# MoE expert stream: wide and narrow experts interleaved chunk by chunk, with re-timed gathers, one-hots, accumulators and early weight loads

A Trainium2 kernel in Tile, reviewed for correctness before it was run.

## The reference

~~~python
import jax
import jax.numpy as jnp
from jax import lax
import numpy as np
D_MODEL = 1024
BATCH = 1
SEQ = 256
DEPTH = 2
EPS = 1e-6
MLA_HEADS = 8
MLA_Q_LORA = 256
MLA_KV_LORA = 128
MLA_NOPE = 128
MLA_ROPE = 64
MLA_V = 128
MLA_QK = MLA_NOPE + MLA_ROPE
MLA_IN = MLA_Q_LORA + MLA_KV_LORA + MLA_ROPE
ROPE_THETA = 10000.0
Q_BLOCK = 128
MLSTM_HEADS = 8
MLSTM_V = D_MODEL // MLSTM_HEADS
MLSTM_QK = MLSTM_V // 2
MLSTM_QK_TOT = MLSTM_HEADS * MLSTM_QK
MLSTM_V_TOT = MLSTM_HEADS * MLSTM_V
MLSTM_IN = 2 * MLSTM_QK_TOT + MLSTM_V_TOT + D_MODEL + 2 * MLSTM_HEADS
MLSTM_CHUNK = 64
CONV_W = 4
GATE_CAP = 15.0
D_FF = 7 * D_MODEL // 2
N_EXPERTS = 8
TOP_K = 2
N_EVEN = (DEPTH + 1) // 2
N_ODD = DEPTH // 2
kernel_name = 'hybrid_mla_mlstm_moe_trunk'
def rmsnorm(x, g):
    xf = x.astype(jnp.float32)
    y = xf * lax.rsqrt(jnp.mean(xf * xf, axis=-1, keepdims=True) + EPS)
    return (y * g.astype(jnp.float32)).astype(x.dtype)
def rope_tables(positions):
    inv = 1.0 / (ROPE_THETA ** (jnp.arange(0, MLA_ROPE, 2, dtype=jnp.float32) / MLA_ROPE))
    ang = positions.astype(jnp.float32)[..., None] * inv
    return jnp.cos(ang), jnp.sin(ang)
def apply_rope(t, cos, sin):
    tf = t.astype(jnp.float32)
    t1, t2 = jnp.split(tf, 2, axis=-1)
    return jnp.concatenate([t1 * cos - t2 * sin, t1 * sin + t2 * cos], axis=-1).astype(t.dtype)
def causal_block_attention(q, k, v):
    B, S, H, DQ = q.shape
    DV = v.shape[-1]
    nb = S // Q_BLOCK
    scale = DQ ** -0.5
    kf = k.astype(jnp.float32)
    vf = v.astype(jnp.float32)
    qb = q.astype(jnp.float32).reshape(B, nb, Q_BLOCK, H, DQ).transpose(1, 0, 2, 3, 4)
    starts = jnp.arange(nb, dtype=jnp.int32) * Q_BLOCK
    kpos = jnp.arange(S, dtype=jnp.int32)
    def one_block(args):
        q_blk, start = args
        s = jnp.einsum('bqhd,bkhd->bhqk', q_blk, kf) * scale
        qpos = start + jnp.arange(Q_BLOCK, dtype=jnp.int32)
        s = jnp.where(kpos[None, :] <= qpos[:, None], s, -jnp.inf)
        p = jax.nn.softmax(s, axis=-1)
        return jnp.einsum('bhqk,bkhd->bqhd', p, vf)
    out = lax.map(one_block, (qb, starts))
    return out.transpose(1, 0, 2, 3, 4).reshape(B, S, H, DV)
def mla_mixer(xn, cos, sin, w_in, q_norm, w_qb, kv_norm, w_kvb, w_out):
    B, S, _ = xn.shape
    proj = xn @ w_in
    c_q = proj[..., :MLA_Q_LORA]
    c_kv = proj[..., MLA_Q_LORA:MLA_Q_LORA + MLA_KV_LORA]
    k_rope = proj[..., MLA_Q_LORA + MLA_KV_LORA:]
    q = (rmsnorm(c_q, q_norm) @ w_qb).reshape(B, S, MLA_HEADS, MLA_QK)
    kv = (rmsnorm(c_kv, kv_norm) @ w_kvb).reshape(B, S, MLA_HEADS, MLA_NOPE + MLA_V)
    q_rot = apply_rope(q[..., MLA_NOPE:], cos[:, :, None, :], sin[:, :, None, :])
    k_rot = apply_rope(k_rope, cos, sin)[:, :, None, :]
    qh = jnp.concatenate([q[..., :MLA_NOPE], q_rot], axis=-1)
    kh = jnp.concatenate([kv[..., :MLA_NOPE], jnp.broadcast_to(k_rot, (B, S, MLA_HEADS, MLA_ROPE))], axis=-1)
    vh = kv[..., MLA_NOPE:]
    o = causal_block_attention(qh, kh, vh)
    return o.reshape(B, S, MLA_HEADS * MLA_V).astype(xn.dtype) @ w_out
def mlstm_chunkwise(q, k, v, i_pre, log_f):
    B, S, H, DK = q.shape
    DV = v.shape[-1]
    L = MLSTM_CHUNK
    NC = S // L
    f32 = jnp.float32
    q = q.astype(f32).transpose(0, 2, 1, 3).reshape(B, H, NC, L, DK) * (DK ** -0.5)
    k = k.astype(f32).transpose(0, 2, 1, 3).reshape(B, H, NC, L, DK)
    v = v.astype(f32).transpose(0, 2, 1, 3).reshape(B, H, NC, L, DV)
    ig = i_pre.astype(f32).transpose(0, 2, 1).reshape(B, H, NC, L)
    lf = log_f.astype(f32).transpose(0, 2, 1).reshape(B, H, NC, L)
    b = jnp.cumsum(lf, axis=-1)
    b_last = b[..., -1]
    a = b_last[..., None] - b + ig
    m_loc = jnp.max(a, axis=-1)
    w = jnp.exp(a - m_loc[..., None])
    c_loc = jnp.einsum('bhcl,bhcld,bhcle->bhcde', w, k, v)
    n_loc = jnp.einsum('bhcl,bhcld->bhcd', w, k)
    def step(carry, inp):
        c, n, m = carry
        cl, nl, ml, bl = inp
        m_new = jnp.maximum(bl + m, ml)
        s_prev = jnp.exp(bl + m - m_new)
        s_loc = jnp.exp(ml - m_new)
        c_new = s_prev[..., None, None] * c + s_loc[..., None, None] * cl
        n_new = s_prev[..., None] * n + s_loc[..., None] * nl
        return (c_new, n_new, m_new), (c, n, m)
    init = (jnp.zeros((B, H, DK, DV), f32), jnp.zeros((B, H, DK), f32), jnp.zeros((B, H), f32))
    xs = (c_loc.transpose(2, 0, 1, 3, 4), n_loc.transpose(2, 0, 1, 3), m_loc.transpose(2, 0, 1), b_last.transpose(2, 0, 1))
    _, (c_prev, n_prev, m_prev) = lax.scan(step, init, xs)
    c_prev = c_prev.transpose(1, 2, 0, 3, 4)
    n_prev = n_prev.transpose(1, 2, 0, 3)
    m_prev = m_prev.transpose(1, 2, 0)
    causal = jnp.tril(jnp.ones((L, L), dtype=bool))
    d = jnp.where(causal, b[..., :, None] - b[..., None, :] + ig[..., None, :], -jnp.inf)
    inter = b + m_prev[..., None]
    m_t = jnp.maximum(inter, jnp.max(d, axis=-1))
    wts = jnp.exp(d - m_t[..., None]) * jnp.einsum('bhctd,bhcsd->bhcts', q, k)
    s_inter = jnp.exp(inter - m_t)
    num = jnp.einsum('bhcts,bhcse->bhcte', wts, v) + s_inter[..., None] * jnp.einsum('bhctd,bhcde->bhcte', q, c_prev)
    den = jnp.sum(wts, axis=-1) + s_inter * jnp.einsum('bhctd,bhcd->bhct', q, n_prev)
    h = num / jnp.maximum(jnp.abs(den), jnp.exp(-m_t))[..., None]
    return h.reshape(B, H, S, DV).transpose(0, 2, 1, 3)
def mlstm_mixer(xn, w_in, conv_w, conv_b, gate_b, head_norm, w_out):
    B, S, _ = xn.shape
    proj = xn @ w_in
    o1 = 2 * MLSTM_QK_TOT
    o2 = o1 + MLSTM_V_TOT
    o3 = o2 + D_MODEL
    qk_raw = proj[..., :o1]
    v = proj[..., o1:o2]
    o_pre = proj[..., o2:o3]
    g_pre = proj[..., o3:]
    qk = lax.conv_general_dilated(qk_raw, conv_w[:, None, :], window_strides=(1,), padding=[(CONV_W - 1, 0)],
                                  dimension_numbers=('NWC', 'WIO', 'NWC'), feature_group_count=o1)
    qk = jax.nn.silu(qk + conv_b)
    q = qk[..., :MLSTM_QK_TOT].reshape(B, S, MLSTM_HEADS, MLSTM_QK)
    k = qk[..., MLSTM_QK_TOT:].reshape(B, S, MLSTM_HEADS, MLSTM_QK)
    gates = g_pre.astype(jnp.float32) + gate_b.astype(jnp.float32)
    gates = GATE_CAP * jnp.tanh(gates / GATE_CAP)
    i_pre = gates[..., :MLSTM_HEADS]
    log_f = jax.nn.log_sigmoid(gates[..., MLSTM_HEADS:])
    h = mlstm_chunkwise(q, k, v.reshape(B, S, MLSTM_HEADS, MLSTM_V), i_pre, log_f)
    h = rmsnorm(h, head_norm.reshape(MLSTM_HEADS, MLSTM_V)).reshape(B, S, MLSTM_V_TOT)
    y = jax.nn.sigmoid(o_pre.astype(jnp.float32)) * h
    return y.astype(xn.dtype) @ w_out
def swiglu(h, wg, wu, wd):
    return (jax.nn.silu(h @ wg) * (h @ wu)) @ wd
def moe_swiglu(h, router, wg, wu, wd):
    logits = (h @ router).astype(jnp.float32)
    top_v, top_i = lax.top_k(logits, TOP_K)
    gates = jax.nn.softmax(top_v, axis=-1)
    combine = jnp.sum(jax.nn.one_hot(top_i, N_EXPERTS, dtype=jnp.float32) * gates[..., None], axis=-2)
    y = jnp.zeros(h.shape, jnp.float32)
    for e in range(N_EXPERTS):
        y = y + combine[..., e:e + 1] * swiglu(h, wg[e], wu[e], wd[e]).astype(jnp.float32)
    return y.astype(h.dtype)
def setup_inputs(seed: int = 0) -> dict:
    key = jax.random.key(seed)
    ks = jax.random.split(key, 32)
    f32 = jnp.float32
    def nrm(k, shape, scale):
        return jax.random.normal(k, shape, f32) * scale
    x = nrm(ks[0], (BATCH, SEQ, D_MODEL), 1.0)
    offs = jax.random.randint(ks[1], (BATCH, 1), 0, 1024, dtype=jnp.int32)
    positions = offs + jnp.arange(SEQ, dtype=jnp.int32)[None, :]
    norm_mix = 1.0 + nrm(ks[2], (DEPTH, D_MODEL), 0.02)
    norm_ffn = 1.0 + nrm(ks[3], (DEPTH, D_MODEL), 0.02)
    final_norm = 1.0 + nrm(ks[4], (D_MODEL,), 0.02)
    mla_w_in = nrm(ks[5], (N_EVEN, D_MODEL, MLA_IN), D_MODEL ** -0.5)
    mla_q_norm = 1.0 + nrm(ks[6], (N_EVEN, MLA_Q_LORA), 0.02)
    mla_w_qb = nrm(ks[7], (N_EVEN, MLA_Q_LORA, MLA_HEADS * MLA_QK), MLA_Q_LORA ** -0.5)
    mla_kv_norm = 1.0 + nrm(ks[8], (N_EVEN, MLA_KV_LORA), 0.02)
    mla_w_kvb = nrm(ks[9], (N_EVEN, MLA_KV_LORA, MLA_HEADS * (MLA_NOPE + MLA_V)), MLA_KV_LORA ** -0.5)
    mla_w_out = nrm(ks[10], (N_EVEN, MLA_HEADS * MLA_V, D_MODEL), (MLA_HEADS * MLA_V) ** -0.5)
    mlstm_w_in = nrm(ks[11], (N_ODD, D_MODEL, MLSTM_IN), D_MODEL ** -0.5)
    mlstm_conv_w = nrm(ks[12], (N_ODD, CONV_W, 2 * MLSTM_QK_TOT), CONV_W ** -0.5)
    mlstm_conv_b = nrm(ks[13], (N_ODD, 2 * MLSTM_QK_TOT), 0.02)
    i_bias = nrm(ks[14], (N_ODD, MLSTM_HEADS), 0.1)
    f_bias = jnp.linspace(3.0, 6.0, MLSTM_HEADS, dtype=f32)[None, :] + nrm(ks[15], (N_ODD, MLSTM_HEADS), 0.1)
    mlstm_gate_b = jnp.concatenate([i_bias, f_bias], axis=-1)
    mlstm_head_norm = 1.0 + nrm(ks[16], (N_ODD, MLSTM_V_TOT), 0.02)
    mlstm_w_out = nrm(ks[17], (N_ODD, MLSTM_V_TOT, D_MODEL), MLSTM_V_TOT ** -0.5)
    ffn_w_gate = nrm(ks[18], (N_EVEN, D_MODEL, D_FF), D_MODEL ** -0.5)
    ffn_w_up = nrm(ks[19], (N_EVEN, D_MODEL, D_FF), D_MODEL ** -0.5)
    ffn_w_down = nrm(ks[20], (N_EVEN, D_FF, D_MODEL), D_FF ** -0.5)
    moe_router = nrm(ks[21], (N_ODD, D_MODEL, N_EXPERTS), D_MODEL ** -0.5)
    moe_w_gate = nrm(ks[22], (N_ODD, N_EXPERTS, D_MODEL, D_FF), D_MODEL ** -0.5)
    moe_w_up = nrm(ks[23], (N_ODD, N_EXPERTS, D_MODEL, D_FF), D_MODEL ** -0.5)
    moe_w_down = nrm(ks[24], (N_ODD, N_EXPERTS, D_FF, D_MODEL), D_FF ** -0.5)
    return {'x': x, 'positions': positions, 'norm_mix': norm_mix, 'norm_ffn': norm_ffn, 'final_norm': final_norm,
            'mla_w_in': mla_w_in, 'mla_q_norm': mla_q_norm, 'mla_w_qb': mla_w_qb, 'mla_kv_norm': mla_kv_norm,
            'mla_w_kvb': mla_w_kvb, 'mla_w_out': mla_w_out, 'mlstm_w_in': mlstm_w_in, 'mlstm_conv_w': mlstm_conv_w,
            'mlstm_conv_b': mlstm_conv_b, 'mlstm_gate_b': mlstm_gate_b, 'mlstm_head_norm': mlstm_head_norm,
            'mlstm_w_out': mlstm_w_out, 'ffn_w_gate': ffn_w_gate, 'ffn_w_up': ffn_w_up, 'ffn_w_down': ffn_w_down,
            'moe_router': moe_router, 'moe_w_gate': moe_w_gate, 'moe_w_up': moe_w_up, 'moe_w_down': moe_w_down}
def reference(x, positions, norm_mix, norm_ffn, final_norm, mla_w_in, mla_q_norm, mla_w_qb, mla_kv_norm,
              mla_w_kvb, mla_w_out, mlstm_w_in, mlstm_conv_w, mlstm_conv_b, mlstm_gate_b, mlstm_head_norm,
              mlstm_w_out, ffn_w_gate, ffn_w_up, ffn_w_down, moe_router, moe_w_gate, moe_w_up, moe_w_down):
    cos, sin = rope_tables(positions)
    for layer in range(DEPTH):
        j = layer // 2
        h = rmsnorm(x, norm_mix[layer])
        if layer % 2 == 0:
            y = mla_mixer(h, cos, sin, mla_w_in[j], mla_q_norm[j], mla_w_qb[j], mla_kv_norm[j], mla_w_kvb[j], mla_w_out[j])
        else:
            y = mlstm_mixer(h, mlstm_w_in[j], mlstm_conv_w[j], mlstm_conv_b[j], mlstm_gate_b[j], mlstm_head_norm[j], mlstm_w_out[j])
        x = x + y.astype(x.dtype)
        h = rmsnorm(x, norm_ffn[layer])
        if layer % 2 == 0:
            y = swiglu(h, ffn_w_gate[j], ffn_w_up[j], ffn_w_down[j])
        else:
            y = moe_swiglu(h, moe_router[j], moe_w_gate[j], moe_w_up[j], moe_w_down[j])
        x = x + y.astype(x.dtype)
    return rmsnorm(x, final_norm)
_drawn_inputs = setup_inputs
def setup_inputs(seed=0):
    import zlib
    import numpy as np
    out = dict(_drawn_inputs(seed))
    spreads = {}
    factors = {'final_norm': 8.216,
     'mla_q_norm': 3.637,
     'mla_kv_norm': 3.295,
     'mlstm_head_norm': 11.102,
     'norm_ffn': 3.403,
     'mlstm_conv_b': 2.94}
    for name, (base, spread) in spreads.items():
        noise = np.random.default_rng([zlib.crc32(name.encode()), seed]).standard_normal(out[name].shape)
        drawn = base * np.exp(spread * noise) if base else spread * noise
        out[name] = jnp.asarray(drawn.astype(out[name].dtype))
    for name, factor in factors.items():
        out[name] = (out[name] * factor).astype(out[name].dtype)
    return out
~~~

## The kernel before

This version passed the check below.

Parts that the change does not touch are left out, as marked.

~~~python
from contextlib import ExitStack
from functools import partial
import numpy as np
import concourse.bass as bass
import concourse.tile as tile
from concourse import mybir
from concourse.masks import make_identity
from concourse._compat import with_exitstack
F32 = mybir.dt.float32
F32R = mybir.dt.float32r
BF16 = mybir.dt.bfloat16
I32 = mybir.dt.int32
AF = mybir.ActivationFunctionType
OP = mybir.AluOpType
AX = mybir.AxisListType
P = 128
S = 256
NT = S // P
D = 1024
KB = D // P
EPS = 1e-6
HEADS = 8
Q_LORA, KV_LORA, NOPE, ROPE, VD = 256, 128, 128, 64, 128
QK = NOPE + ROPE
MLA_IN = Q_LORA + KV_LORA + ROPE
DFF = 3584
NCH = DFF // 512
NE = 8
MASKED = -1e30
SHIFT = 1000.0
TWO_PI = 6.283185307179586
NB_RAW = 10
NB_HI = 4
NB_LO = 4
AHEAD = 3
PUT_OFF = "put off"
LAST = 10
T_LAG = 2
T_LAST = 1
EARLY = (0, 2, 0), (0, 2, 1), (0, 1, 1), (0, 3, 0)
WIDE = (True, False, True, False, True, False, True, False)
N = 64
def _ranks():
    wide, narrow = [iter(r) for r in (range(sum(WIDE)), range(sum(WIDE), len(WIDE)))]
    return [next(wide if w else narrow) for w in WIDE]
def _parts_of_two_pi():
    parts, rest = [], TWO_PI
    for bits in (8, 8, 8):
        m, e = np.frexp(rest)
        piece = float(np.ldexp(np.floor(m * 2**bits), e - bits))
        parts.append(piece)
        rest -= piece
    parts.append(float(np.float32(rest)))
    return parts
@with_exitstack
def trunk(ctx: ExitStack, tc: tile.TileContext, out, rope_inv, x, positions, norm_mix, norm_ffn,
          final_norm, mla_w_in, mla_q_norm, mla_w_qb, mla_kv_norm, mla_w_kvb, mla_w_out, mlstm_w_in,
          mlstm_w_gates, mlstm_conv_w, mlstm_conv_b, mlstm_gate_b, mlstm_head_norm, mlstm_w_out, ffn_w_gate,
          ffn_w_up, ffn_w_down, moe_w_gate, moe_w_up, moe_w_down, router_rows):
    nc = tc.nc
    one = ctx.enter_context(tc.tile_pool(name="one", bufs=1))
    weights = ctx.enter_context(tc.tile_pool(name="weights", bufs=1))
    big = ctx.enter_context(tc.tile_pool(name="big", bufs=1))
    work = ctx.enter_context(tc.tile_pool(name="work", bufs=2))
    psum = ctx.enter_context(tc.tile_pool(name="psum", bufs=1, space=bass.MemoryType.PSUM))
# ... lines 66 to 69 left out
    def const(shape, dtype, name):
        return one.tile(shape, dtype, name=name, tag=name)
    def bigt(shape, dtype, name):
        return big.tile(shape, dtype, name=uniq(name), tag="big", bufs=6)
    SINGLE = {"junk", "oh", "slots", "act0", "act1", "hid0", "hid1"}
    SHARED = {"lat": "hid", "qr": "act", "rope_u": "ye_hi", "rope_v": "ye_lo", "pr": "act", "pT": "hid", "conv": "hid",
              "qks": "act", "y": "hid", "pack0": "hT_hi", "pack1": "hT_lo", "pack2": "ye_hi", "pos_i": "oh",
              "pos_f": "slots", "ang": "ohT", "turns": "ohT", "gt": "oh", "eq": "ohT", "raw_g": "ohT", "rg": "ohT",
              "kr": "ohT", "cx": "oh", "rows": "hT_hi", "rb": "slots", "g_rows": "oh", "nM": "ye_hi", "gr": "ohT",
              "Mr": "ohT", "oh_r": "junk"}
    turn, both = {"act": 0, "hid": 0}, [1]
    def tmp(shape, dtype, name):
# ... lines 82 to 85 left out
        return work.tile(shape, dtype, name=uniq(name), tag=tag, bufs=2 if tag not in SINGLE else 1)
    def ps(tag, shape, dtype=F32):
        return psum.tile(shape, dtype, name=uniq("ps_" + tag), tag=tag, bufs=4)
    def load(src, shape, key=None):
# ... lines 90 to 92 left out
        t = weights.tile([P, 2048], F32, name=uniq("raw"), tag="raw", bufs=NB_RAW)
# ... lines 94 to 101 left out
    chores = []
    begun = [False]
    def load_early(src, key):
        early[key] = bigt([P] + list(src.shape[1:]), F32, "early")
# ... lines 106 to 110 left out
    class Stream:
        def __init__(self):
            self.items, self.ready, self.later, self.at = [], [], [], 0
        def piece(self, src, shape, use, after=None, key=None):
            raw = []
# ... lines 116 to 124 left out
        def fill(self, upto, sub=nc.vector):
            while len(self.ready) < upto and self.at + len(self.ready) < len(self.items):
                self.ready.append(self.items[self.at + len(self.ready)][0](sub))
        def soon(self, n, f):
            self.later.append([n, f])
        def run(self):
# ... lines 131 to 143 left out
    def split(v, sub=nc.vector):
# ... lines 145 to 147 left out
        hi = weights.tile([P, 1024], F32R, name=uniq("whi"), tag="whi", bufs=NB_HI)[:, :n]
        lo = weights.tile([P, 1024], F32R, name=uniq("wlo"), tag="wlo", bufs=NB_LO)[:, :n]
# ... lines 150 to 165 left out
        return hi, lo
    def mm3(o, l, r, start, stop):
        nc.tensor.matmul(o, l[0], r[0], start=start, stop=False)
        nc.tensor.matmul(o, l[0], r[1], start=False, stop=False)
        nc.tensor.matmul(o, l[1], r[0], start=False, stop=stop)
    def mm3s(terms):
        for o, l, r, start, _ in terms:
            nc.tensor.matmul(o, l[0], r[0], start=start, stop=False)
            nc.tensor.matmul(o, l[1], r[0], start=False, stop=False)
        for o, l, r, _, stop in terms:
            nc.tensor.matmul(o, l[0], r[1], start=False, stop=stop)
    def mm2s(terms):
        for o, l, r, start, _ in terms:
            nc.tensor.matmul(o, l, r[0], start=start, stop=False)
# ... lines 180 to 187 left out
    PACKS = [("pack0", [(norm_mix[0:1].rearrange("l (b p) -> (l b) p", p=P), 8)]),
# ... lines 189 to 194 left out
    NCOL = 83
# ... lines 196 to 249 left out
    R = 32 + HEADS
# ... lines 251 to 265 left out
    def gain(i):
        return col[:, i:i + 1]
    def rsqrt_steps(ssq, scales, name):
        n = ssq.shape[1]
        v = tmp([P, n], F32, name + "_v")
# ... lines 271 to 291 left out
    def rsqrt_pool(ssq, width, name):
# ... lines 293 to 303 left out
        return y
    def rsqrt(ssq, scales, name):
        y, steps = rsqrt_steps(ssq, scales, name)
        for step in steps:
            step()
        return y
    def square_sum(src, acc):
        junk = tmp([P, 1024], BF16, "junk")[:, :int(np.prod(src.shape[1:]))]
        nc.scalar.activation(junk, src, AF.Square, accum_out=acc)
    class Turned:
# ... lines 314 to 336 left out
        def rsqrt(self, name):
            return rsqrt(self.ssq, [(0, NT, D)], name)
    def gain_split(hi, lo, t, i):
        n = t.shape[1]
        for j in range(n):
# ... lines 342 to 344 left out
        return first.ins, second.ins
    def tok(pair, k, b):
        return pair[0][:, k, b * P:(b + 1) * P], pair[1][:, k, b * P:(b + 1) * P]
    def at(pair, *idx):
        return pair[0][idx], pair[1][idx]
    def add_to_x(p, b, h):
# ... lines 351 to 353 left out
    class Out:
# ... lines 355 to 357 left out
        def weights(self, i):
            raw = load(self.w[i], [P, 2, D])
            return [split(raw[:, kk]) for kk in range(2)]
        def rows(self, i, pair, wps=None, between={}):
            wps = wps or self.weights(i)
            final = i == KB // 2 - 1
# ... lines 364 to 375 left out
    def rope(dst, src, cb, sb, n):
        H = ROPE // 2
# ... lines 378 to 625 left out
    rows_at = ctx.enter_context(tc.tile_pool(name="rows_at", bufs=1, space=bass.MemoryType.DRAM))
    gain_router = rows_at.tile([NE, D], F32, name="gain_router")
# ... lines 628 to 633 left out
    def router_pair(g):
        return gain_router[None, 2 * g:2 * g + 2].to_broadcast([P, 2, D])
    def dot(acc, a, b):
        junk = tmp([P, 1024], BF16, "junk")
        nc.vector.tensor_tensor_reduce(junk, a, b, 1.0, 0.0, OP.mult, OP.add, acc)
# ... lines 639 to 642 left out
    wo_wr = one.tile([P, KB, NE], F32, name="wo_wr", tag="sin")
# ... lines 644 to 654 left out
    class Chunk:
        def __init__(self, aT, r, nb, wg, wu, wd, c, down, before):
            self.nb, self.wd, self.c, self.down = nb, wd, c, down
            self.hid = []
# ... lines 659 to 730 left out
    wg = weights.tile([P, KB, 2, 2 * HEADS], F32R, name=uniq("whi"), tag="whi", bufs=NB_HI)
# ... lines 732 to 762 left out
    G = 2 * HEADS
# ... lines 764 to 813 left out
    def by_token(c0):
        pv = [ps("a", [P, 512]) for _ in range(NT)]
        for i in range(2):
            raw = load(mlstm_w_in[c0 // 512, i], [P, 4, 512])
            for k2 in range(2):
                wp = split(raw[:, 2 * k2:2 * k2 + 2])
                for b in range(NT):
                    for kk in range(2):
                        k = 4 * i + 2 * k2 + kk
                        mm3(pv[b], tok(aT, k, b), at(wp, slice(None), kk), k == 0, k == KB - 1)
        return pv
    wo_pair = one.tile([P, KB, 2, NE], F32R, name="wo_pair", tag="cq")
    nc.scalar.copy(wo_pair[:, :, 0], wo_wr)
    nc.vector.tensor_sub(wo_pair[:, :, 1], wo_wr, wo_pair[:, :, 0].bitcast(F32))
    vx = bigt([P, NT, HEADS, VD + 1], F32, "vx")
# ... lines 829 to 841 left out
    for h in range(HEADS):
        e = ps("b", [P, 3, P])
        ef = e.rearrange("p a c -> p (a c)")
        nc.tensor.matmul(ef, identb, masks.rearrange("p a c -> p (a c)"), start=True, stop=False)
        nc.tensor.matmul(ef, pick[:, h:h + 1].to_broadcast([R, P]), nM.rearrange("p a c -> p (a c)"),
                         start=False, stop=True)
        ex = tmp([P, 3, P], F32, "pr")
        nc.scalar.activation(ex[:, 0:2], e[:, 0:2], AF.Exp, bias=gg[:, 0, h:h + 1])
        nc.scalar.activation(ex[:, 2], e[:, 2], AF.Exp, bias=gg[:, 1, h:h + 1])
        s = ps("b", [P, 3, P])
        part = slice((h % 2) * 64, (h % 2) * 64 + 64)
        qh, kh = qk[part, h // 2], qk[part, 4 + h // 2]
        nc.tensor.matmul(s[:, 0:2], kh[:, :P], qh, start=True, stop=True)
# ... lines 855 to 859 left out
    for h in range(HEADS):
        wt = wts[h // 4][:, h % 4]
        n = ps("b", [P, NT, VD + 1])
        nc.tensor.matmul(n[:, 0], wt[:, 0], vx[:, 0, h], start=True, stop=True)
        nc.tensor.matmul(n[:, 1], wt[:, 1], vx[:, 0, h], start=True, stop=False)
        nc.tensor.matmul(n[:, 1], wt[:, 2], vx[:, 1, h], start=False, stop=True)
        dh = den[:, 2 * h:2 * h + 2]
        nc.vector.scalar_tensor_tensor(dh, n[:, :, VD], -1.0, floor[:, :, h], op0=OP.mult, op1=OP.max)
        nc.vector.tensor_tensor(dh, n[:, :, VD], dh, op=OP.max)
        for b in range(NT):
            square_sum(n[:, b, :VD], hsq[:, 2 * h + b:2 * h + b + 1])
        hm.append(wt[:, 0:2])
        nc.vector.tensor_copy(hm[h], n[:, :, :VD])
    nc.vector.reciprocal(den, den)
    nc.gpsimd.tensor_mul(hsq, hsq, den)
    nc.gpsimd.tensor_mul(hsq, hsq, den)
    r = rsqrt_pool(hsq, VD, "head")
    nc.gpsimd.tensor_mul(r, r, den)
    og = bigt([P, NT, D], F32, "og")
    for h in range(2):
        pv = by_token(2048 + h * 512)
        for b in range(NT):
            nc.scalar.activation(og[:, b, h * 512:(h + 1) * 512], pv[b], AF.Sigmoid, scale=rx[:, b:b + 1])
    for e, c, i in EARLY[:3]:
        load_early(moe_w_down[e, 2 * c + i], (e, c, i))
    x_gain = bigt([P, NT, D], F32, "x_gain")
    ssq_h = const([P, 2, NT], F32, "ssq_h")
    lg = const([P, NT, NE], F32, "lg")
    gt = tmp([P, NT, NE, NE], F32, "gt")
    eq = tmp([P, NT, NE, NE], F32, "eq")
    rank = const([P, NT, NE], F32, "rank")
    sel = const([P, NT, NE], BF16, "sel")
    slot = const([P, NT, NE], F32, "slot")
    slots = tmp([P, S], F32, "slots")
    nc.gpsimd.iota(slots, pattern=[[1, S]], base=-int(SHIFT), channel_multiplier=0,
                   allow_small_or_imprecise_dtypes=True)
    gains = []
    for h in range(2):
        gains.append(tmp([P, 512], F32, ("ye_hi", "ye_lo")[h]))
        nc.gpsimd.dma_start(gains[h], norm_ffn[1:2, h * 512:(h + 1) * 512].to_broadcast([P, 512]))
    def times_gain(b, h):
        part = slice(h * 512, (h + 1) * 512)
        nc.vector.tensor_mul(x_gain[:, b, part], xs[:, b, part], gains[h])
    def square(b, h):
        square_sum(xs[:, b, h * 512:(h + 1) * 512], ssq_h[:, h, b:b + 1])
    def compare():
        full = [P, NE, NE]
        for b in range(NT):
            other = lg[:, b][:, None, :].to_broadcast(full)
            mine = lg[:, b][:, :, None].to_broadcast(full)
            nc.vector.tensor_tensor(gt[:, b], other, mine, op=OP.is_gt)
            nc.vector.tensor_tensor(eq[:, b], other, mine, op=OP.is_equal)
            nc.vector.tensor_mul(eq[:, b], eq[:, b], earlier)
        nc.vector.tensor_add(gt, gt, eq)
        nc.vector.tensor_reduce(rank, gt, axis=AX.X, op=OP.add)
        nc.vector.tensor_scalar(sel, rank, 2.0, None, op0=OP.is_lt)
    l_rows = ps("a", [2 * NE, S])
    def logit_rows(i, pair):
        for j in range(2):
            k = 2 * i + j
            for n in range(2):
                nc.tensor.matmul(l_rows, wo_pair[:, k].rearrange("p a e -> p (a e)"), pair[n][:, j],
                                 start=k + n == 0, stop=k == KB - 1 and n == 1)
        if i < HEADS // 2 - 1:
            return
        l_sb.append(tmp([2 * NE, S], F32, "ohT"))
        nc.scalar.copy(l_sb[0], l_rows)
    l_sb, l_p, pp = [], [], []
    def logits():
# ... lines 929 to 935 left out
    def places():
        pp.append(ps("a", [P, 3, NE]))
        p = pp[0]
        nc.tensor.matmul(p[:, 0], beforeb, sel[:, 0], start=True, stop=True)
        nc.tensor.matmul(p[:, 1], onesb, sel[:, 0], start=True, stop=False)
        nc.tensor.matmul(p[:, 1], beforeb, sel[:, 1], start=False, stop=True)
        nc.tensor.matmul(p[:, 2], onesb, sel[:, 0], start=True, stop=False)
        nc.tensor.matmul(p[:, 2], onesb, sel[:, 1], start=False, stop=True)
        nc.vector.scalar_tensor_tensor(slot, sel, -SHIFT, p[:, 0:2], op0=OP.mult, op1=OP.add)
        ohs.append(one_hot(0, 0))
# ... lines 946 to 953 left out
    cnt = one.tile([P, NT, NE], F32, name="cnt", tag="lf")
    few = one.tile([P, 4, NE], F32, name="few", tag="gl")
    place = one.tile([P, NE, NE], F32, name="place", tag="cos")
    slot_at = one.tile([P, NT, NE], F32, name="slot_at", tag="nF")
    cw_at = one.tile([P, NT, NE], F32, name="cw_at", tag="floor")
    ids = one.tile([P, NE], I32, name="ids", tag="x_wr")
    twice = one.tile([P, N], F32, name="twice", tag="sin")
# ... lines 961 to 963 left out
    def two_best():
        nc.vector.tensor_scalar(is1, rank, 0.0, None, op0=OP.is_equal)
        nc.vector.tensor_scalar(is2, rank, 1.0, None, op0=OP.is_equal)
        nc.vector.tensor_reduce(top[:, 0], lg, axis=AX.X, op=OP.max)
        nc.vector.tensor_mul(tt, lg, is2)
# ... lines 969 to 972 left out
    def one_hot(e, base):
        oh = tmp([P, NT, P], F32, "oh")
        for b in range(NT):
            nc.vector.tensor_scalar(oh[:, b], slots[:, base:base + P], slot[:, b, e:e + 1], None, op0=OP.is_equal)
        return oh
    def expert_places():
        nc.vector.memset(cnt[:, 1, 0:1], SHIFT)
        full = [P, NE, NE]
        other, mine = cnt[:, 1][:, None, :].to_broadcast(full), cnt[:, 1][:, :, None].to_broadcast(full)
        more = tmp([P, 2, NE, NE], F32, "Mr")
        nc.vector.tensor_tensor(more[:, 0], other, mine, op=OP.is_gt)
        nc.vector.tensor_tensor(more[:, 1], other, mine, op=OP.is_equal)
        nc.vector.tensor_mul(more[:, 1], more[:, 1], earlier)
        nc.vector.tensor_add(more[:, 0], more[:, 0], more[:, 1])
        nc.vector.tensor_reduce(few[:, 0], more[:, 0], axis=AX.X, op=OP.add)
        nc.vector.tensor_tensor(place, by_place[:, :, None].to_broadcast(full), few[:, 0][:, None, :].to_broadcast(full),
                                op=OP.is_equal)
        nc.vector.tensor_scalar(few[:, 1], slots[:, :NE], SHIFT, None, op0=OP.add)
        nc.vector.tensor_mul(more[:, 0], place, few[:, 1][:, None, :].to_broadcast(full))
        nc.vector.tensor_reduce(few[:, 2], more[:, 0], axis=AX.X, op=OP.add)
        nc.vector.tensor_copy(ids, few[:, 2])
    def at_places(dst, src):
        full = [P, NT, NE, NE]
        each = tmp(full, F32, "Mr")
        nc.vector.tensor_tensor(each, place[:, None].to_broadcast(full), src[:, :, None].to_broadcast(full), op=OP.mult)
        nc.vector.tensor_reduce(dst, each, axis=AX.X, op=OP.add)
    def slots_at_places():
        at_places(slot_at, slot)
        nc.vector.tensor_scalar(few[:, 3], few[:, 0], sum(WIDE) - 0.5, float(P - N), op0=OP.is_ge, op1=OP.mult)
        nc.vector.tensor_add(slot, slot, few[:, 3][:, None, :].to_broadcast([P, NT, NE]))
        nc.vector.tensor_add(cnt[:, 0], cnt[:, 0], few[:, 3])
        nc.vector.tensor_reduce(most, cnt[:, 0], axis=AX.X, op=OP.max)
        nc.vector.tensor_scalar(over, most[0:1], float(P), None, op0=OP.is_gt)
    def expert_at(n):
        if n == 0:
            return 0
        if not numbers:
            numbers.extend(nc.values_load_multi_w_load_instructions(
                ids[0:1, :], engines=[nc.sync.engine], min_val=0, max_val=NE - 1,
                skip_runtime_bounds_check_because="a sum of expert numbers of which one alone is taken")[1])
        return numbers[n]
    numbers = []
    def one_hot_at(n):
        oh = tmp([P, NT, P], F32, "oh")
        m = P if WIDE[n] else N
        for b in range(NT):
            nc.vector.tensor_scalar(oh[:, b].rearrange("p (a c) -> p a c", c=m),
                                    slots[:, None, :m].to_broadcast([P, P // m, m]), slot_at[:, b, n:n + 1], None,
                                    op0=OP.is_equal)
        return oh
    def to_experts(b, h):
        times_gain(b, h)
        square(b, h)
    out_mlstm = Out(mlstm_w_out, to_experts)
    while chores:
        chores.pop(0)()
    ys = []
    for h2 in range(HEADS // 2):
        t = ps("a", [P, 2, S])
        y = tmp([P, 2, NT, VD], F32, "y")
        for j in range(2):
            h = 2 * h2 + j
            for b in range(NT):
                nc.vector.scalar_tensor_tensor(y[:, j, b], hm[h][:, b], r[:, 2 * h + b:2 * h + b + 1],
# ... lines 1037 to 1039 left out
        hi = tmp([P, 2, S], F32R, "ye_hi" if late else "hT_hi")
        lo = tmp([P, 2, S], F32R, "ye_lo" if late else "hT_lo")
        gain_split(hi, lo, t, COL_HN + 2 * h2)
        ys.append((hi, lo))
        if h2:
            logit_rows(h2 - 1, ys[h2 - 1])
        if h2 == 1:
            out_mlstm.rows(0, ys[0])
    tokens, act, hid, hT, acc, frow = {}, {}, {}, {}, {}, []
    def expert_chunk(e, c):
        for w, after in ((moe_w_gate, gated), (moe_w_up, upped)):
            p = []
            for i in range(2):
                moe.piece(lambda w=w, i=i: w[expert_at(e), c, i], [P, 4, 512], partial(inner, e, i, p),
                          partial(after, e, c, p) if i else None)
    def inner(e, i, p, j, w):
        if i + j == 0:
            p.append(ps("a", [P, 512]))
        xg = tokens[e][0]
        k = 4 * i + 2 * j
        if not WIDE[e]:
            mm2s([(p[0], xg[:, k + kk], at(w, slice(None), kk), k + kk == 0, k + kk == KB - 1) for kk in range(2)])
            return
        mm3s([(p[0], (xg[:, 0, k + kk], xg[:, 1, k + kk]), at(w, slice(None), kk), k + kk == 0, k + kk == KB - 1)
              for kk in range(2)])
    def gated(e, c, p):
        act[e, c] = tmp([P, 512], F32, "act")
        if WIDE[e]:
            nc.scalar.activation(act[e, c], p[0], AF.Silu, scale=tokens[e][2])
        else:
            nc.scalar.copy(act[e, c], p[0])
        if c == 3 and e + 1 < NE:
            oh = one_hot_at(e + 1)
            if WIDE[e + 1]:
                pair = bigt([P, 2, KB, P], F32R, "xg")
                parts, moving = (pair[:, 0], pair[:, 1]), oh
            else:
                pair = bigt([P, KB, P], F32R, "xg")
                parts = pair[:, :, :N], pair[:, :, N:]
                moving = tmp([P, NT, N], F32, "oh_r")
                for b in range(NT):
                    nc.vector.tensor_scalar(moving[:, b], oh[:, b, :N], norm[0][:, b:b + 1], None, op0=OP.mult)
            for k4 in range(2):
                moe.soon(2 + 2 * k4, partial(gather, moving, parts, k4))
            tokens[e + 1] = [pair, None, None]
            moe.soon(6, partial(of_slots, e + 1, oh))
        elif c == 3:
            frow.append(bigt([P, D], F32, "frow"))
            nc.gpsimd.dma_start(frow[0], final_norm[None, :].to_broadcast([P, D]))
    def upped(e, c, p):
        h = tmp([P, 512], F32, "hid")
        a = act.pop((e, c))
        if WIDE[e]:
            nc.vector.scalar_tensor_tensor(h, p[0], tokens[e][2], a, op0=OP.mult, op1=OP.mult)
        else:
            nc.scalar.copy(h, p[0])
        at_end = (e, c) == (NE - 1, NCH - 1)
        def then(f):
            f() if at_end else moe.soon(2, f)
        def both_parts():
            t = ps("a", [P, 2, 4, N])
            for n, src in enumerate((a, h)):
                for j in range(4):
                    nc.tensor.matmul(t[:, n, j], src[:, j * P:(j + 1) * P], twice, start=n + j == 0, stop=n + j == 4)
            pair = tmp([P, 4, P], F32R, "hT_hi")
            hid = tmp([P, 2, 4, N], F32, "hT_lo")
            hT[e, c] = pair
            def product():
                nc.scalar.activation(hid[:, 0], t[:, 0], AF.Silu)
                nc.vector.tensor_mul(hid[:, 1], t[:, 1], hid[:, 0])
                then(parts)
            def parts():
                nc.scalar.copy(pair[:, :, :N], hid[:, 1])
                nc.vector.tensor_sub(pair[:, :, N:], hid[:, 1], pair[:, :, :N].bitcast(F32))
            then(product)
        def transposed():
# ... lines 1116 to 1118 left out
            hi = tmp([P, 4, P], F32R, "hT_hi")
            lo = tmp([P, 4, P], F32R, "hT_lo")
            hT[e, c] = hi, lo
            def parts():
                nc.scalar.copy(hi, t)
                nc.vector.tensor_sub(lo, t, hi.bitcast(F32))
            then(parts)
        moe.soon(T_LAST if at_end else T_LAG, transposed if WIDE[e] else both_parts)
    def expert_down(e, c):
        for i in range(1 if (e, c) == (NE - 1, NCH - 1) else 2):
            moe.piece(lambda i=i: moe_w_down[expert_at(e), 2 * c + i], [P, 2, D], partial(outer, e, c, i),
                      partial(summed, e) if i and c == NCH - 1 else None, (e, c, i))
    def outer(e, c, i, j, w):
        k = 2 * i + j
        for h in range(2):
            if c + k == 0:
                acc[h] = ps("b", [P, 512])
        if not WIDE[e]:
            mm2s([(acc[h], hT[e, c][:, k], at(w, slice(None), slice(h * 512, h * 512 + 512)),
                   c + k == 0, c == NCH - 1 and k == 3) for h in range(2)])
            return
        mm3s([(acc[h], at(hT[e, c], slice(None), k), at(w, slice(None), slice(h * 512, h * 512 + 512)),
               c + k == 0, c == NCH - 1 and k == 3) for h in range(2)])
    def summed(e):
        ye = []
        for h in range(2):
            hi = tmp([P, 512], F32R, "ye_hi")
            nc.scalar.copy(hi, acc[h])
            ye.append([hi])
        for h in range(2):
            lo = tmp([P, 512], F32R, "ye_lo")
            nc.vector.tensor_sub(lo, acc[h], ye[h][0].bitcast(F32))
            ye[h].append(lo)
        for h in range(2):
            for b in range(NT):
                moe.soon(1 + h, partial(scatter, e, h, b, ye[h]))
    def last_down(e, c):
        tiles, ye = [], []
        def get(h, kk, sub):
            if not tiles:
                tiles.extend([tables] + [tmp([P, 512], F32, tag) for tag in ("act1", "hid1", "junk")])
                for n, t in enumerate(tiles):
                    nc.sync.dma_start(t, moe_w_down[expert_at(e), 2 * c + 1, :, n % 2, n // 2 * 512:(n // 2 + 1) * 512])
            return split(tiles[2 * h + kk], sub)
        def use(h, kk, w):
            if WIDE[e]:
                mm3(acc[h], at(hT[e, c], slice(None), 2 + kk), w, False, kk == 1)
            else:
                mm2s([(acc[h], hT[e, c][:, 2 + kk], w, False, kk == 1)])
        def half_summed(h):
            hi = tmp([P, 512], F32R if h == 0 else F32, "ye_hi")
            nc.scalar.copy(hi, acc[h])
            if h == 0:
                lo = tmp([P, 512], F32R, "ye_lo")
                nc.vector.tensor_sub(lo, acc[h], hi.bitcast(F32))
                ye.append((hi, lo))
            else:
                scattered(0, ye[0])
                scattered(1, (hi,))
        def scattered(h, ye):
            for b in range(NT):
                scatter(e, h, b, ye)
                to_final_norm(b, h)
        for h in range(2):
            for kk in range(2):
                moe.items.append((partial(get, h, kk), partial(use, h, kk), partial(half_summed, h) if kk else None))
    halves = [slice(0, 512), slice(512, 1024)]
    fin = []
    def to_final_norm(b, h):
        if not fin:
            fin.append(bigt([P, NT, D], F32, "fin"))
            fin.append([tmp([P, 2], F32, "fin_s") for _ in range(NT)])
        nc.scalar.activation(tmp([P, 512], BF16, "oh"), xs[:, b, halves[h]], AF.Square, accum_out=fin[1][b][:, h:h + 1])
        if h == 0:
            nc.gpsimd.tensor_mul(fin[0][:, b, halves[h]], xs[:, b, halves[h]], frow[0][:, halves[h]])
    def final_norm_out():
        ov = out.rearrange("o (b p) d -> p (o b) d", p=P)
        for b in range(NT):
            ssq, xg = fin[1][b], fin[0]
            both = tmp([P, 1], F32, "fin_b")
            nc.vector.tensor_add(both, ssq[:, 0:1], ssq[:, 1:2])
            r = rsqrt(both, [(0, 1, D)], "fin")
            nc.scalar.activation(xg[:, b, halves[0]], xg[:, b, halves[0]], AF.Copy, scale=r)
            nc.vector.scalar_tensor_tensor(xg[:, b, halves[1]], xs[:, b, halves[1]], r, frow[0][:, halves[1]],
                                           op0=OP.mult, op1=OP.mult)
            for part in halves:
                nc.sync.dma_start(ov[:, b, part], xg[:, b, part])
    def scatter(e, h, b, ye):
        ohT = tokens[e][1]
        p = ps("b", [P, 512])
        for n, part in enumerate(ye):
            nc.tensor.matmul(p, ohT[:, b * P:(b + 1) * P] if part.dtype == F32R else ohT[:, b * P:(b + 1) * P].bitcast(F32),
                             part, start=n == 0, stop=n == len(ye) - 1)
        xo = xs[:, b, h * 512:(h + 1) * 512]
        nc.vector.scalar_tensor_tensor(xo, p, cw_at[:, b, e:e + 1], xo, op0=OP.mult, op1=OP.add)
    moe = Stream()
    for e in range(NE):
        for c in range(NCH):
            expert_chunk(e, c)
            if e + c:
                expert_down(*((e, c - 1) if c else (e - 1, NCH - 1)))
    expert_down(NE - 1, NCH - 1)
    last_down(NE - 1, NCH - 1)
    for e, c, i in EARLY[3:]:
        load_early(moe_w_down[e, 2 * c + i], (e, c, i))
    first = out_mlstm.weights(HEADS // 2 - 3)
    region = ExitStack()
    region.enter_context(in_order())
    nearly = out_mlstm.weights(HEADS // 2 - 2)
    out_mlstm.rows(HEADS // 2 - 3, ys[-3], first, {4: partial(logit_rows, HEADS // 2 - 1, ys[-1]), 6: logits})
    last = out_mlstm.weights(HEADS // 2 - 1)
    out_mlstm.rows(HEADS // 2 - 2, ys[-2], nearly, {2: places})
    moe.fill(1)
    out_mlstm.rows(HEADS // 2 - 1, ys[-1], last, {4: partial(moe.fill, 2, PUT_OFF)})
    load_parts(0, NCH - 2, 1, [tmp([P, 512], F32, tag) for tag in ("ye_hi", "ye_lo", "ye_hi", "ye_lo")])
    moe.fill(3, PUT_OFF)
    def their_weights():
        nc.gpsimd.tensor_mul(top[:, 1], top[:, 1], norm[0])
        nc.scalar.activation(top[:, 0], top[:, 1], AF.Sigmoid, scale=-1.0)
        nc.scalar.activation(top[:, 1], top[:, 1], AF.Sigmoid)
        nc.scalar.activation(warm, top[:, 1], AF.Silu)
    def combine_weights():
# ... lines 1241 to 1244 left out
        at_places(cw_at, cw)
    def by_slot(oh, dtype):
        ohT = tmp([P, S], dtype, "ohT")
        t = ps("a", [P, S])
        for b in range(NT):
            nc.tensor.transpose(t[:, b * P:(b + 1) * P], oh[:, b], ident)
        nc.scalar.copy(ohT, t)
        return ohT
    def scales(oh):
        p = ps("a", [P, 1])
        for b in range(NT):
            nc.tensor.matmul(p, oh[:, b], norm[0][:, b:b + 1], start=b == 0, stop=b == NT - 1)
        scale = tmp([P, 1], F32, "scale")
        nc.scalar.copy(scale, p)
        return scale
    def gathered(oh, k4):
        t = ps("a", [P, 4, oh.shape[2]])
        for b in range(NT):
            for j in range(4):
                k = 4 * k4 + j
                nc.tensor.matmul(t[:, j], x_gain[:, b, k * P:(k + 1) * P], oh[:, b],
                                 start=b + j == 0, stop=b == NT - 1 and j == 3)
        return t
    def gather(oh, parts, k4):
        t = gathered(oh, k4)
        hi, lo = [part[:, 4 * k4:4 * k4 + 4] for part in parts]
        nc.scalar.copy(hi, t)
        nc.vector.tensor_sub(lo, t, hi.bitcast(F32))
    pair = bigt([P, 2, KB, P], F32R, "xg")
    tokens[0] = [pair, None, None]
    ssq = tmp([P, NT], F32, "moe_s")
    nc.vector.tensor_add(ssq, ssq_h[:, 0], ssq_h[:, 1])
    norm = [rsqrt_pool(ssq, D, "moe")]
    both[0] = 0
    turn.update(act=1, hid=1)
    load_parts(0, 1, 0, [tables] + [tmp([P, 512], F32, tag) for tag in ("act", "hid", "junk")])
    turn.update(act=0, hid=0)
    first_parts = pair[:, 0], pair[:, 1]
    gather(ohs[0], first_parts, 0)
    while put_off:
        put_off.pop(0)()
    gather(ohs[0], first_parts, 1)
    moe.fill(4)
    their_weights()
    def of_slots(e, oh):
        tokens[e][1:] = by_slot(oh, F32R), scales(oh) if WIDE[e] else None
    moe.soon(3, partial(of_slots, 0, ohs[0]))
    moe.soon(4, expert_places)
    moe.soon(5, combine_weights)
    moe.soon(9, slots_at_places)
    moe.run()
    region.close()
    final_norm_out()
    rv = nc.values_load(over[0:1, 0:1], min_val=0, max_val=1)
    xg = bigt([P, KB, P], F32, "xg")
    with tc.If(rv > 0):
        for e in range(NE):
            oh = one_hot(e, P)
            ohT, scale = by_slot(oh, F32), scales(oh)
            for k4 in range(2):
                nc.vector.tensor_copy(xg[:, 4 * k4:4 * k4 + 4], gathered(oh, k4))
            acc = [ps("b", [P, 512]) for _ in range(2)]
            for c in range(NCH):
                gu = []
                for w in (moe_w_gate[e], moe_w_up[e]):
# ... lines 1310 to 1320 left out
                for j in range(4):
                    nc.tensor.transpose(t[:, j], hid[:, j * P:(j + 1) * P], ident)
                hT = tmp([P, 4, P], F32, "hT_hi")
                nc.vector.tensor_copy(hT, t)
                for i in range(2):
                    raw = load(moe_w_down[e, 2 * c + i], [P, 2, D])
                    for h in range(2):
                        for kk in range(2):
                            j = 2 * i + kk
                            nc.tensor.matmul(acc[h], hT[:, j], raw[:, kk, h * 512:(h + 1) * 512],
                                             start=c == 0 and j == 0, stop=c == NCH - 1 and j == 3)
            for h in range(2):
                ye = tmp([P, 512], F32, "ye_hi")
                nc.scalar.copy(ye, acc[h])
                for b in range(NT):
                    p = ps("a", [P, 512])
                    nc.tensor.matmul(p, ohT[:, b * P:(b + 1) * P], ye, start=True, stop=True)
                    xo = xs[:, b, h * 512:(h + 1) * 512]
                    nc.vector.scalar_tensor_tensor(xo, p, cw[:, b, e:e + 1], xo, op0=OP.mult, op1=OP.add)
# ... lines 1340 to 1343 left out
_AS_THEY_ARE = ["x", "positions", "norm_mix", "norm_ffn", "final_norm", "mla_q_norm", "mla_w_qb", "mla_kv_norm",
# ... lines 1345 to 1363 left out
def kernel(**inputs):
    import concourse.bacc as bacc
    from concourse.bass_utils import run_bass_kernel_spmd as run
    nc = bacc.Bacc("TRN2", target_bir_lowering=False, num_devices=1)
    power = (10000.0 ** (np.arange(0, ROPE, 2) / ROPE)).astype(np.float32)
    inv = (np.float32(1.0) / power)[None, :]
    arrays = {"rope_inv_dram": np.ascontiguousarray(inv)}
    args = {"rope_inv": nc.dram_tensor("rope_inv_dram", inv.shape, F32, kind="ExternalInput").ap()}
    for name, a in _laid_out(inputs).items():
        arrays[f"{name}_dram"] = a
        args[name] = nc.dram_tensor(f"{name}_dram", a.shape, mybir.dt.from_np(a.dtype), kind="ExternalInput").ap()
    rows = np.ascontiguousarray(np.swapaxes(inputs["moe_router"][0], 0, 1))
    arrays["router_rows_dram"] = rows
    args["router_rows"] = nc.dram_tensor("router_rows_dram", rows.shape, F32, kind="ExternalInput").ap()
    args["out"] = nc.dram_tensor("out_dram", (1, S, D), F32, kind="ExternalOutput").ap()
# ... lines 1379 to 1383 left out
~~~

## The change

The change stops running the eight experts one after another. It runs them in pairs, one wide (128 slots) and one narrow (64 slots), alternating their FFN chunks so that weight traffic and matrix work are spread more evenly. `_chunks()` gives the order and `GATHERED` names the chunk at which each later expert's tokens are gathered. Each expert of a pair gets its own PSUM accumulators `acc[e, h]`, scatter moves to the "a" banks, and for every expert after expert 0 the transposed one-hot is built only near the end of the expert, with its one-hot made on GpSimd. One early-loaded weight block is dropped so that the second gathered token tile fits in the "big" slots.

~~~diff
--- before.py
+++ after.py
@@ -36,14 +36,24 @@
 PUT_OFF = "put off"
 LAST = 10
 T_LAG = 2
 T_LAST = 1
-EARLY = (0, 2, 0), (0, 2, 1), (0, 1, 1), (0, 3, 0)
+EARLY = (0, 2, 0), (0, 2, 1), (0, 1, 1)
 WIDE = (True, False, True, False, True, False, True, False)
 N = 64
 def _ranks():
     wide, narrow = [iter(r) for r in (range(sum(WIDE)), range(sum(WIDE), len(WIDE)))]
     return [next(wide if w else narrow) for w in WIDE]
+def _chunks():
+    order = []
+    for e in range(0, NE, 2):
+        first = 2 if e == 0 else 1
+        order += [(e, c) for c in range(first)]
+        for c in range(first, NCH):
+            order += [(e + 1, c - first), (e, c)]
+        order += [(e + 1, c) for c in range(NCH - first, NCH)]
+    return order
+GATHERED = {(0, 1): 1} | {(e, 3 + 2 * n): e + 2 + n for e in range(0, NE - 2, 2) for n in range(2)}
 def _parts_of_two_pi():
     parts, rest = [], TWO_PI
     for bits in (8, 8, 8):
         m, e = np.frexp(rest)
@@ -879,9 +889,9 @@
     for h in range(2):
         pv = by_token(2048 + h * 512)
         for b in range(NT):
             nc.scalar.activation(og[:, b, h * 512:(h + 1) * 512], pv[b], AF.Sigmoid, scale=rx[:, b:b + 1])
-    for e, c, i in EARLY[:3]:
+    for e, c, i in EARLY[:2]:
         load_early(moe_w_down[e, 2 * c + i], (e, c, i))
     x_gain = bigt([P, NT, D], F32, "x_gain")
     ssq_h = const([P, 2, NT], F32, "ssq_h")
     lg = const([P, NT, NE], F32, "lg")
@@ -1011,15 +1021,15 @@
                 ids[0:1, :], engines=[nc.sync.engine], min_val=0, max_val=NE - 1,
                 skip_runtime_bounds_check_because="a sum of expert numbers of which one alone is taken")[1])
         return numbers[n]
     numbers = []
-    def one_hot_at(n):
+    def one_hot_at(n, on):
         oh = tmp([P, NT, P], F32, "oh")
         m = P if WIDE[n] else N
         for b in range(NT):
-            nc.vector.tensor_scalar(oh[:, b].rearrange("p (a c) -> p a c", c=m),
-                                    slots[:, None, :m].to_broadcast([P, P // m, m]), slot_at[:, b, n:n + 1], None,
-                                    op0=OP.is_equal)
+            on.tensor_scalar(oh[:, b].rearrange("p (a c) -> p a c", c=m),
+                             slots[:, None, :m].to_broadcast([P, P // m, m]), slot_at[:, b, n:n + 1], None,
+                             op0=OP.is_equal)
         return oh
     def to_experts(b, h):
         times_gain(b, h)
         square(b, h)
@@ -1067,11 +1077,12 @@
         if WIDE[e]:
             nc.scalar.activation(act[e, c], p[0], AF.Silu, scale=tokens[e][2])
         else:
             nc.scalar.copy(act[e, c], p[0])
-        if c == 3 and e + 1 < NE:
-            oh = one_hot_at(e + 1)
-            if WIDE[e + 1]:
+        if (e, c) in GATHERED:
+            n = GATHERED[e, c]
+            oh = one_hot_at(n, nc.vector)
+            if WIDE[n]:
                 pair = bigt([P, 2, KB, P], F32R, "xg")
                 parts, moving = (pair[:, 0], pair[:, 1]), oh
             else:
                 pair = bigt([P, KB, P], F32R, "xg")
@@ -1080,11 +1091,14 @@
                 for b in range(NT):
                     nc.vector.tensor_scalar(moving[:, b], oh[:, b, :N], norm[0][:, b:b + 1], None, op0=OP.mult)
             for k4 in range(2):
                 moe.soon(2 + 2 * k4, partial(gather, moving, parts, k4))
-            tokens[e + 1] = [pair, None, None]
-            moe.soon(6, partial(of_slots, e + 1, oh))
-        elif c == 3:
+            tokens[n] = [pair, None, None]
+            if WIDE[n]:
+                moe.soon(6, partial(slot_scales, n, oh))
+        elif c == 4 and e:
+            moe.soon(2, partial(slots_back, e, one_hot_at(e, nc.gpsimd)))
+        if (e, c) == (NE - 2, 3):
             frow.append(bigt([P, D], F32, "frow"))
             nc.gpsimd.dma_start(frow[0], final_norm[None, :].to_broadcast([P, D]))
     def upped(e, c, p):
         h = tmp([P, 512], F32, "hid")
@@ -1131,24 +1145,24 @@
     def outer(e, c, i, j, w):
         k = 2 * i + j
         for h in range(2):
             if c + k == 0:
-                acc[h] = ps("b", [P, 512])
+                acc[e, h] = ps("b", [P, 512])
         if not WIDE[e]:
-            mm2s([(acc[h], hT[e, c][:, k], at(w, slice(None), slice(h * 512, h * 512 + 512)),
+            mm2s([(acc[e, h], hT[e, c][:, k], at(w, slice(None), slice(h * 512, h * 512 + 512)),
                    c + k == 0, c == NCH - 1 and k == 3) for h in range(2)])
             return
-        mm3s([(acc[h], at(hT[e, c], slice(None), k), at(w, slice(None), slice(h * 512, h * 512 + 512)),
+        mm3s([(acc[e, h], at(hT[e, c], slice(None), k), at(w, slice(None), slice(h * 512, h * 512 + 512)),
                c + k == 0, c == NCH - 1 and k == 3) for h in range(2)])
     def summed(e):
         ye = []
         for h in range(2):
             hi = tmp([P, 512], F32R, "ye_hi")
-            nc.scalar.copy(hi, acc[h])
+            nc.scalar.copy(hi, acc[e, h])
             ye.append([hi])
         for h in range(2):
             lo = tmp([P, 512], F32R, "ye_lo")
-            nc.vector.tensor_sub(lo, acc[h], ye[h][0].bitcast(F32))
+            nc.vector.tensor_sub(lo, acc[e, h], ye[h][0].bitcast(F32))
             ye[h].append(lo)
         for h in range(2):
             for b in range(NT):
                 moe.soon(1 + h, partial(scatter, e, h, b, ye[h]))
@@ -1161,17 +1175,17 @@
                     nc.sync.dma_start(t, moe_w_down[expert_at(e), 2 * c + 1, :, n % 2, n // 2 * 512:(n // 2 + 1) * 512])
             return split(tiles[2 * h + kk], sub)
         def use(h, kk, w):
             if WIDE[e]:
-                mm3(acc[h], at(hT[e, c], slice(None), 2 + kk), w, False, kk == 1)
+                mm3(acc[e, h], at(hT[e, c], slice(None), 2 + kk), w, False, kk == 1)
             else:
-                mm2s([(acc[h], hT[e, c][:, 2 + kk], w, False, kk == 1)])
+                mm2s([(acc[e, h], hT[e, c][:, 2 + kk], w, False, kk == 1)])
         def half_summed(h):
             hi = tmp([P, 512], F32R if h == 0 else F32, "ye_hi")
-            nc.scalar.copy(hi, acc[h])
+            nc.scalar.copy(hi, acc[e, h])
             if h == 0:
                 lo = tmp([P, 512], F32R, "ye_lo")
-                nc.vector.tensor_sub(lo, acc[h], hi.bitcast(F32))
+                nc.vector.tensor_sub(lo, acc[e, h], hi.bitcast(F32))
                 ye.append((hi, lo))
             else:
                 scattered(0, ye[0])
                 scattered(1, (hi,))
@@ -1204,23 +1218,24 @@
             for part in halves:
                 nc.sync.dma_start(ov[:, b, part], xg[:, b, part])
     def scatter(e, h, b, ye):
         ohT = tokens[e][1]
-        p = ps("b", [P, 512])
+        p = ps("a", [P, 512])
         for n, part in enumerate(ye):
             nc.tensor.matmul(p, ohT[:, b * P:(b + 1) * P] if part.dtype == F32R else ohT[:, b * P:(b + 1) * P].bitcast(F32),
                              part, start=n == 0, stop=n == len(ye) - 1)
         xo = xs[:, b, h * 512:(h + 1) * 512]
         nc.vector.scalar_tensor_tensor(xo, p, cw_at[:, b, e:e + 1], xo, op0=OP.mult, op1=OP.add)
     moe = Stream()
-    for e in range(NE):
-        for c in range(NCH):
-            expert_chunk(e, c)
-            if e + c:
-                expert_down(*((e, c - 1) if c else (e - 1, NCH - 1)))
+    before = None
+    for e, c in _chunks():
+        expert_chunk(e, c)
+        if before:
+            expert_down(*before)
+        before = e, c
     expert_down(NE - 1, NCH - 1)
     last_down(NE - 1, NCH - 1)
-    for e, c, i in EARLY[3:]:
+    for e, c, i in EARLY[2:]:
         load_early(moe_w_down[e, 2 * c + i], (e, c, i))
     first = out_mlstm.weights(HEADS // 2 - 3)
     region = ExitStack()
     region.enter_context(in_order())
@@ -1286,9 +1301,14 @@
     gather(ohs[0], first_parts, 1)
     moe.fill(4)
     their_weights()
     def of_slots(e, oh):
-        tokens[e][1:] = by_slot(oh, F32R), scales(oh) if WIDE[e] else None
+        slots_back(e, oh)
+        slot_scales(e, oh)
+    def slots_back(e, oh):
+        tokens[e][1] = by_slot(oh, F32R)
+    def slot_scales(e, oh):
+        tokens[e][2] = scales(oh)
     moe.soon(3, partial(of_slots, 0, ohs[0]))
     moe.soon(4, expert_places)
     moe.soon(5, combine_weights)
     moe.soon(9, slots_at_places)
~~~

## The check

The check is the build for the chip, then a run in the instruction-level simulator with its race detector on. The run must end, and the outputs must be finite and agree with the reference within bounds. The ways it can end:

A. it passes
B. a data race: two accesses to the same memory (SBUF, PSUM or DRAM) that nothing orders, a PSUM bank conflict among them
C. a semaphore race: a wait that different increments can meet, or an increment or clear that is not ordered with a wait and can change what the wait sees
D. deadlock or hang: instructions wait on each other for ever, whether the build finds the cycle, the simulator stops, or the run times out
E. NaN or inf turns up in an output or on the way
F. wrong values: finite, but they differ from the reference by more than the check allows
G. a read of memory that was never written or still holds another tile's data, or an access out of bounds
H. the build refuses the kernel: no space, an operand or instruction that the hardware rules do not allow, or a check of the builder such as low-precision accumulation
I. the chip stops the program with an error

## The review, before the run

**Order of work.** `_chunks()` yields (0,0), (0,1), (1,0), (0,2), (1,1), (0,3), (1,2), and so on. Each chunk is followed by the down projection of the chunk before it. A `[P, 4, 512]` piece is two splits of 1024, so a chunk is 8 items and a down is 4. That gives (0,0) = items 1-8, (0,1) = 9-16, down(0,0) = 17-20, (1,0) = 21-28, down(0,1) = 29-32.

**Single-buffer tag "junk" (least trust).**
- Before the stream starts, `load_parts(0, 1, 0, [tables] + [tmp([P, 512], F32, tag) for tag in ("act", "hid", "junk")])` parks `moe_w_down[0, 2]` in four tiles, one of them in "junk". "junk" is in `SINGLE`, so it has one slot. The last reader of that tile is the split for down(0,1), i = 0, at items 29-30.
- `gated(0, 1)` runs after item 12. `GATHERED` has `(0, 1): 1`, and expert 1 is narrow, so it executes `moving = tmp([P, NT, N], F32, "oh_r")`. `SHARED` maps `"oh_r": "junk"`, so `moving` needs the same slot.
- The old code gathered expert 1 at `c == 3`, after down(0,1), when the slot was free. Now the gather comes first.
- The dependencies close into a cycle. `moving` waits for the down(0,1) split. `gather(moving, …)` writes xg1 and waits for `moving`. `inner(1, …)` at items 21-28 waits for xg1. The split for item 29 needs a `whi`/`wlo` slot, and there are four of each (`NB_HI`, `NB_LO`).
- Those slots go out in code order. Items 21-24 take them and cannot release them until their matmuls have xg1. A lookahead of `AHEAD = 3` does not reach item 29 from item 12.
- `in_order()` also puts the Vector write of `moving` ahead of everything later. Reordering other ready work would not break the cycle, because it runs through slots and data.

**"big", 6 slots.** At `gated(0,1)` the live tiles are `x_gain`, three early blocks, xg0 and xg1, which is exactly 6. By (0,3) the early blocks have been used. At (0,5) there are `x_gain` and xg0 to xg3, which is 5. Safe.

**PSUM.** The four "b" banks hold `acc[e, 0:2]` and `acc[e+1, 0:2]`. `summed(0)` frees a pair before down(2,0), and `summed(1)` frees one before down(3,0). Scatter now uses "a", whose users are all short. Safe.

**"ohT", 2 slots.** ohT0 lives until `scatter(0)`, and ohT1 is made at (1,4). ohT2 at (2,4) comes after ohT0 is released. The `Mr` uses are over by about item 9. Safe.

**"oh", 1 slot.** Wide gathers finish with it at +6 items, and slot builds at +2. The next user is at least a chunk plus a down away. Safe.

**"scale", 2 slots.** In the stream only wide experts use it, and at most two are live. Safe.

**act0, hid0, hT_hi, hT_lo.** Chunk and down still alternate, so these keep their old spacing. Safe.

**ye_hi/ye_lo.** `load_parts(0, NCH - 2, 1, …)` holds both slots of each until down(0,5). `summed(0)` comes after down(0,6). Safe.

**Order of values.** `slots_at_places` at `soon(9)` precedes `one_hot_at(1)` after item 12. `expert_places` at 4 precedes the first `expert_at(1)` near item 18. For e > 0, `tokens[e][1]` is set at (e,4) plus 2, before `summed(e)`. Safe.

**GpSimd one-hot.** It reads and writes only SBUF. The Trainium skill's "GPSIMD Engine Reference" denies that engine PSUM, and none is touched. Safe.

**Numerics.** The products per expert are unchanged. The order in which experts add into `xs` is unchanged too, expert 0 to expert 7.

Everything closes except "junk", where the single slot is requested by work that its current holder cannot finish without. The slot allocator should find this while building.

Chances: A 5%, B 1%, C 1%, D 86%, E 1%, F 2%, G 2%, H 2%, I 0%.

Forecast: D.

## The result

The version deadlocked.

~~~text
DeadlockException: Deadlock detected!
Tile oh_r_927_4428 (needed by I-4429, InstTensorScalarPtr from kernel.py::1092) is waiting for a slot of tag 'junk' of pool 'work' (bufs=1); all of that tag's slots are held by junk_876_4204.
Tile raw_1000_4742 (needed by I-4743, InstDMACopy from kernel.py::107) is waiting for a slot of tag 'raw' of pool 'weights' (bufs=10); all of that tag's slots are held by raw_921_4408, raw_931_4442, raw_937_4475, raw_946_4529, raw_954_4558, raw_960_4581, raw_965_4599, raw_981_4660, raw_989_4693, raw_995_4718.
If the tiles on a line above must be live at the same time, raise bufs= for their tag or give some of them another tag.
  line 1399, in kernel: with tile.TileContext(nc) as tc:
~~~

## The repair

A later version passed the same check. Against the failing version:

~~~diff
--- before.py
+++ after.py
@@ -1285,20 +1285,18 @@
         hi, lo = [part[:, 4 * k4:4 * k4 + 4] for part in parts]
         nc.scalar.copy(hi, t)
         nc.vector.tensor_sub(lo, t, hi.bitcast(F32))
     pair = bigt([P, 2, KB, P], F32R, "xg")
     tokens[0] = [pair, None, None]
     ssq = tmp([P, NT], F32, "moe_s")
     nc.vector.tensor_add(ssq, ssq_h[:, 0], ssq_h[:, 1])
     norm = [rsqrt_pool(ssq, D, "moe")]
     both[0] = 0
-    turn.update(act=1, hid=1)
-    load_parts(0, 1, 0, [tables] + [tmp([P, 512], F32, tag) for tag in ("act", "hid", "junk")])
     turn.update(act=0, hid=0)
     first_parts = pair[:, 0], pair[:, 1]
     gather(ohs[0], first_parts, 0)
     while put_off:
         put_off.pop(0)()
     gather(ohs[0], first_parts, 1)
     moe.fill(4)
     their_weights()
     def of_slots(e, oh):
~~~

## Why

**Code order.** The holder comes first. Before `moe.run()`, `load_parts(0, 1, 0, [tables] + [tmp([P, 512], F32, tag) for tag in ("act", "hid", "junk")])` puts a quarter of the block `(0, 1, 0)`, that is `moe_w_down[0, 2]`, into the only "junk" slot. "junk" is in `SINGLE`. Next comes the waiter, `moving = tmp([P, NT, N], F32, "oh_r")`, which `"oh_r": "junk"` sends to the same slot. Last comes the reader that would free the slot, in `expert_down(0, 1)`.

**The count.** A chunk is 8 stream items and a down projection is 4. `_chunks()` begins (0,0), (0,1), (1,0), which gives:

- (0,0): items 1-8
- (0,1): items 9-16
- down(0,0): items 17-20
- (1,0): items 21-28
- down(0,1): items 29-32

`GATHERED` holds `(0, 1): 1`, and expert 1 is narrow, so `gated(0, 1)` asks for `oh_r` after item 12. The "junk" quarter is split at item 29 or 30. In the old code the gather stood at `c == 3`, after item 36, when that split had been issued.

**The cycle.** `moving` waits for the slot and the slot waits for the split. The split comes later in the same stream. Items 21-28 need expert 1's `xg`, which `gather` makes from `moving`. The whole stretch is inside `in_order()`, whose body is left out. If it keeps each engine in code order, Vector stands at the write of `moving`, TensorE at the gather's matmul, and ScalarE at the gather's `nc.scalar.copy(hi, t)`.

**The message.** `oh_r_927_4428` is needed by line 1092, which is the `tensor_scalar` into `moving`. It waits for `junk_876_4204`, whose lower numbers fit the earlier place in the code. `square_sum` and `dot` also name tiles "junk", but those are used up by their own instruction. The second line follows from the first. The weight DMAs run on until ten `raw` tiles that are still held fill `NB_RAW = 10`, and `raw_1000_4742` finds no slot. More `raw` buffers would not free "junk".

**The repair.** Deleting the `load_parts(0, 1, 0, …)` line removes the holder. `oh_r` then finds "junk" free as soon as the short uses before it end. The block presumably arrives through an ordinary `raw` tile; `piece` is partly left out. This cures the cycle, because no tile is now held in "junk" across the gather. Its price is one early load.

The deleted `turn.update(act=1, hid=1)` only served that call. The next line, `turn.update(act=0, hid=0)`, sets both back, so the deletion has no effect of its own.

The passing version keeps everything else: the chunk order, the gather at `(0, 1)`, `acc[e, h]`, scatter in "a", the GpSimd one-hot and the shorter `EARLY`. Together, without the held tile, they pass this check. The early gather is still half of the cause, since the held tile was harmless under the old order.

**Not settled.** The message does not say whether slots and data alone would lock the build without `in_order()`. It does not show which pieces own the ten `raw` tiles. It does not show whether another tag for `oh_r`, or a second "junk" buffer, would fit in SBUF (not run).

## On a chip

The build stops, so no program reaches a chip, and the slot wait itself belongs to the builder's allocation. If the order were forced anyway, either an instruction would wait on one behind it, and the Trainium skill's "Debugging Trainium Hangs" lists unsatisfiable waits as a cause of hangs, or `moving` would overwrite weights not yet read. Neither was run; this rests on that page and the code.

## The review in hindsight

The review was right on the letter, the tag, the holder and the waiter. The deciding step was to resolve `"oh_r": "junk"` through `SHARED` and `SINGLE`. It then set the new request "after item 12" against the old holder's last reader "at items 29-30". The old version's `c == 3` served as the control.

One link is less sure than it was written. The review closed the cycle with "Items 21-24 take them and cannot release them until their matmuls have xg1", that is, through the four `whi`/`wlo` slots. The tool's message names no `whi` or `wlo` waiter, only `oh_r` and `raw`.

That fits a nearer stop. With each engine in code order, ScalarE would halt at the gather's `nc.scalar.copy(hi, t)`, two items after the request, probably before the `whi` slots run out. The review mentioned `in_order()` only as an addition, and its body is left out. The `whi` path may be a true second cycle, but the run does not show it.

The review did not foresee the exhausted `raw` slots. They are a consequence and do not change the forecast.

Its other closed points ("big", "ohT", PSUM "b", the values' order) agree with the repaired version, which keeps all of them and passes.

## What to carry to other kernels

When a change moves work earlier in a stream, list every tile that work allocates and resolve its name through any table of shared tags. For each tag whose slots may all be held at that point, single-slot tags first, find the last reader of each holder and compare its place in code order with the new request. Prefetched data parked in a scratch slot is a long-lived holder: check whether each later request for that tag comes after its last read in code order. In a deadlock message, look first for the line whose holder cannot finish; a full load queue beside it may only be the backlog.
